# A change to a kernel

A Trainium2 kernel in raw Bass. Each change is traced through the code before it is run; then its result is given, and at the end why.

## The inputs

From the reference program:

~~~python
D_MODEL = 1024
BATCH = 1
SEQ = 128
DEPTH = 2
DEC_BATCH = 1
DEC_SEQ = 2048
PAST_LEN = 256
GRID_W = 64
N_MIXERS = 2
N_ATTN_LAYERS = (DEPTH + 1) // 2
N_MLSTM_LAYERS = DEPTH // 2
HEAD_DIM = 64
N_HEADS = D_MODEL // HEAD_DIM
N_KV_HEADS = N_HEADS // 4
GROUP = N_HEADS // N_KV_HEADS
WINDOW = 128
QBLK = 128
KWIN = QBLK + 2 * WINDOW
ROPE_BASE = 10000.0
ATTN_Q_DIM = N_HEADS * HEAD_DIM
ATTN_KV_DIM = N_KV_HEADS * HEAD_DIM
ATTN_IN_DIM = 2 * ATTN_Q_DIM + 2 * ATTN_KV_DIM
M_HEADS = 8
M_HD = D_MODEL // M_HEADS
M_DIM = M_HEADS * M_HD
M_CHUNK = 64
M_IN_DIM = 5 * M_DIM + 4 * M_HEADS
EPS = 1e-6
kernel_name = 'hybrid_dit_swa_mlstm_step'
_drawn_inputs = setup_inputs
def setup_inputs(seed: int = 0) -> dict:
    key = jax.random.key(seed)
    ks = jax.random.split(key, 24)
    def nrm(k, shape, s):
        return s * jax.random.normal(k, shape, dtype=jnp.float32)
    D = D_MODEL
    i_bias = nrm(ks[19], (N_MLSTM_LAYERS, 2, M_HEADS), 0.1)
    f_bias = 3.0 + nrm(ks[20], (N_MLSTM_LAYERS, 2, M_HEADS), 0.5)
    b_gates = jnp.stack([i_bias[:, 0], f_bias[:, 0], i_bias[:, 1], f_bias[:, 1]], axis=1).reshape(N_MLSTM_LAYERS, 4 * M_HEADS)
    return {
        'x_prompt': nrm(ks[0], (BATCH, SEQ, D), 1.0),
        'x_sample': nrm(ks[1], (DEC_BATCH, DEC_SEQ, D), 1.0),
        'cache_k': nrm(ks[2], (DEC_BATCH, N_ATTN_LAYERS, PAST_LEN, N_KV_HEADS, HEAD_DIM), 1.0),
        'cache_v': nrm(ks[3], (DEC_BATCH, N_ATTN_LAYERS, PAST_LEN, N_KV_HEADS, HEAD_DIM), 1.0),
        'state_C': nrm(ks[4], (DEC_BATCH, N_MLSTM_LAYERS, 2, M_HEADS, M_HD, M_HD), 0.5),
        'state_n': nrm(ks[5], (DEC_BATCH, N_MLSTM_LAYERS, 2, M_HEADS, M_HD), 0.5),
        'state_m': nrm(ks[6], (DEC_BATCH, N_MLSTM_LAYERS, 2, M_HEADS), 0.5),
        'c': nrm(ks[7], (DEC_BATCH, D), 1.0),
        'c_ctx': nrm(ks[8], (D,), 1.0),
        'attn_norm_w': 1.0 + nrm(ks[9], (N_ATTN_LAYERS, D), 0.02),
        'attn_ada_w': nrm(ks[10], (N_ATTN_LAYERS, D, 3 * D), 0.5 * D ** -0.5),
        'attn_ada_b': nrm(ks[11], (N_ATTN_LAYERS, 3 * D), 0.02),
        'attn_w_in': nrm(ks[12], (N_ATTN_LAYERS, D, ATTN_IN_DIM), D ** -0.5),
        'attn_sink': nrm(ks[13], (N_ATTN_LAYERS, N_HEADS), 0.5),
        'attn_w_out': nrm(ks[14], (N_ATTN_LAYERS, ATTN_Q_DIM, D), ATTN_Q_DIM ** -0.5),
        'mlstm_norm_w': 1.0 + nrm(ks[15], (N_MLSTM_LAYERS, D), 0.02),
        'mlstm_ada_w': nrm(ks[16], (N_MLSTM_LAYERS, D, 3 * D), 0.5 * D ** -0.5),
        'mlstm_ada_b': nrm(ks[17], (N_MLSTM_LAYERS, 3 * D), 0.02),
        'mlstm_w_in': nrm(ks[18], (N_MLSTM_LAYERS, D, M_IN_DIM), D ** -0.5),
        'mlstm_b_gates': b_gates,
        'mlstm_w_out': nrm(ks[21], (N_MLSTM_LAYERS, M_DIM, D), M_DIM ** -0.5),
        'final_norm_w': 1.0 + nrm(ks[22], (D,), 0.02),
    }
def setup_inputs(seed=0):
    import zlib
    import numpy as np
    out = dict(_drawn_inputs(seed))
    spreads = {}
    factors = {'state_m': 11.548,
     'attn_norm_w': 2.898,
     'attn_sink': 64.0,
     'final_norm_w': 21.443,
     'cache_k': 8.0,
     'cache_v': 8.0,
     'state_C': 3.294,
     'state_n': 3.922}
    for name, (base, spread) in spreads.items():
        noise = np.random.default_rng([zlib.crc32(name.encode()), seed]).standard_normal(out[name].shape)
        drawn = base * np.exp(spread * noise) if base else spread * noise
        out[name] = __import__('jax').numpy.asarray(drawn.astype(out[name].dtype))
    for name, factor in factors.items():
        out[name] = (out[name] * factor).astype(out[name].dtype)
    return out
~~~

## The kernel

This version passes the check below. Parts that the changes do not touch are left out, as marked.

~~~python
from contextlib import ExitStack
import concourse.bass as bass
from concourse import mybir
F32 = mybir.dt.float32
F32R = mybir.dt.float32r
BF16 = mybir.dt.bfloat16
ALU = mybir.AluOpType
ACT = mybir.ActivationFunctionType
AX = mybir.AxisListType
ds = bass.ds
P = 128
D = 1024
KT = D // P
SAMPLE = 2048
NS = SAMPLE // P
CTX = NS
NT = NS + 1
T = NT * P
PAST = 256
HD = 64
# ... lines 21 to 27 left out
NG = len(GROUPS)
KPAD = PAST
KLAT = KPAD + P
KREQ = KLAT + SAMPLE + P
KCOLS = KREQ + P
VT_LAT = KLAT // P
VT_REQ = KREQ // P
VTILES = KCOLS // P
# ... lines 36 to 47 left out
def settle(E, eng):
    eng.sem_inc(E.s_tick, 1)
class NormTranspose:
    def __init__(self, E, ctx, layer, src, src_ready):
        nc = E.nc
        self.E, self.layer, self.src, self.src_ready = E, layer, src, src_ready
        sb = lambda n, s, d=F32: ctx.enter_context(nc.sbuf_tensor(f"{n}{layer}", s, d))
        sem = lambda n: E.semaphore(f"{n}{layer}")
# ... lines 56 to 69 left out
        self.bank = [E.bank[4:6], E.bank[6:8]]
# ... lines 71 to 76 left out
    def act_stats(self, eng, n, j):
        self.src_ready(eng, n, j)
        eng.wait_ge(self.s_tp, free(n))
        eng.activation(self.xn[j][:, :], self.src[j][:, :], ACT.Square,
                       accum_out=self.ss[:, j:j + 1]).then_inc(self.s_sq, 1)
        eng.wait_ge(self.s_sq, over(n))
        eng.wait_ge(self.s_rs, free(n))
        eng.activation(self.std[:, j:j + 1], self.ss[:, j:j + 1], ACT.Sqrt,
                       bias=self.E.eps[:, 0:1], scale=1.0 / D).then_inc(self.s_std, 1)
# ... lines 86 to 102 left out
    def act_modulate(self, eng, n, j, cond):
        E, l = self.E, self.layer
        eng.wait_ge(self.s_tp, over(n))
        eng.wait_ge(self.s_lo, free(n))
        for k in range(4):
            last = eng.activation(self.htmp[j][:, k, :], self.bank[j][0][:, k * P:(k + 1) * P],
                                  ACT.Identity, bias=E.hshift[:, l, cond, k:k + 1],
                                  scale=E.hscale[:, l, cond, k:k + 1])
        last.then_inc(self.s_ha, 1)
    def dve_modulate(self, eng, n, j, cond):
        E, l = self.E, self.layer
# ... lines 114 to 128 left out
def phase_pre(E):
    nc = E.nc
    with ExitStack() as ctx:
        sb = lambda n, s, d=F32: ctx.enter_context(nc.sbuf_tensor(n, s, d))
        sem = lambda n: E.semaphore(n)
# ... lines 134 to 159 left out
        with nc.Block() as block:
# ... lines 161 to 289 left out
            def _(pe):
                pe.sem_inc(N.s_tp, 2)
                pe.wait_ge(s_const, 96)
                pe.transpose(vecps[:, 0:48], vecrows[:, :], E.ident[0:48, 0:48]).then_inc(s_vec, 1)
# ... lines 294 to 300 left out
                for n in range(12):
# ... lines 302 to 304 left out
                    if c < 4:
# ... lines 306 to 311 left out
                        if c == 3:
                            pe.wait_ge(s_adause, n + 1)
                            pe.sem_inc(s_modpe, 1)
                    else:
# ... lines 316 to 322 left out
                        pe.sem_inc(s_adause, 1)
                pe.wait_ge(s_ckc, 1)
                pair_loop(pe, lambda n, j, i, last: N.pe_transpose(pe, n, j))
class Projection:
    def __init__(self, E, ctx, tag, blocks_per_iter):
        nc = E.nc
        self.E, self.B = E, blocks_per_iter
        sb = lambda n, s, d=F32: ctx.enter_context(nc.sbuf_tensor(f"{tag}_{n}", s, d))
        sem = lambda n: E.semaphore(f"{tag}_{n}")
# ... lines 332 to 339 left out
    def sp_load(self, sp, n, pieces):
        sp.wait_ge(self.s_lo, n * 2)
        settle(self.E, sp)
        for c0, src in pieces:
            w = src.shape[-1]
            sp.dma_start(self.raw[:, :, c0:c0 + w], src).then_inc(self.s_raw, 16)
# ... lines 346 to 358 left out
    def pe_unit(self, pe, n, g, bank):
        E = self.E
# ... lines 361 to 372 left out
        if g == NG - 1:
            pe.wait_ge(self.s_unit, n * NG + g + 1)
            pe.sem_inc(self.s_used, 1)
def phase_attn(E):
    nc = E.nc
    SWAP = [(p + 16) % 32 for p in range(32)]
    with ExitStack() as ctx:
# ... lines 380 to 394 stand in the diff
        negm = sb("negm", [P, 2, 2])
        rsum = sb("rsum", [P, 2, 2])
        sarg = sb("sarg", [P, 2, 2])
        esink = sb("esink", [P, 2, 2])
        den = sb("den", [P, 2, 2])
        rden = sb("rden", [P, 2, 2])
        kvout = sb("kvout", [P, 2, HD])
        J = Projection(E, ctx, "attn", 5)
        s_cs = [sem(f"rotary_loaded{b}") for b in range(2)]
        (s_shuf, s_cos, s_rope, s_gexp, s_gden, s_release, s_kdup, s_vT, s_vS, s_kvo, s_kvst, s_ckl, s_cvl,
         s_const, s_pad, s_sin) = (sem(x) for x in (
            "shuffled", "times_cos", "rotated", "gate_exp", "gate_denominator", "proj_bank_free", "k_doubled",
# ... lines 407 to 420 stand in the diff
            return t0 * P, lat * P, (t1 - t0) * P - lat * P
        with nc.Block() as block:
            @block.sync
            def _(sp):
                sp.dma_start(sink[:, :], E.a["attn_sink"].partition_broadcast(P)).then_inc(s_const, 16)
                with sp.Fori(0, NKV) as kv:
                    rope = 0
                    def load_weights(m):
                        if kinds[m] == "kv":
                            pieces = [(0, w_in[:, :, ds(kv * HD + 2 * D, HD)]),
                                      (HD, w_in[:, :, ds(kv * HD + 2 * D + NKV * HD, HD)])]
                        else:
                            col = (0 if kinds[m] == "q" else D) + (m - 1) // 2 * P
                            pieces = [(0, w_in[:, :, ds(kv * (2 * P) + col, P)])]
                        J.sp_load(sp, kv * 5 + m, pieces)
                    load_weights(0)
                    for m, kind in enumerate(kinds):
                        if m < 4:
                            load_weights(m + 1)
                        if kind == "kv":
                            sp.wait_ge(s_S, kv * (2 * NU))
# ... lines 442 to 450 stand in the diff
                                b = rope % 2
                                if rope >= 2:
                                    sp.wait_ge(s_rope, kv * ROPES + rope - 1)
                                else:
# ... lines 455 to 457 left out
                        if kind == "kv":
                            sp.wait_ge(s_kvo, kv * 2 + 2)
                            settle(E, sp)
                            with nc.allow_non_contiguous_dma(reason="rows of one head"):
                                sp.dma_start(E.new_k[:, ds(kv * HD, HD)], kvout[:, 0, :]).then_inc(s_kvst, 16)
                                sp.dma_start(E.new_v[:, ds(kv * HD, HD)], kvout[:, 1, :]).then_inc(s_kvst, 16)
                        if kind == "g":
                            sub = m // 2 - 1
                            sp.wait_ge(s_og, kv * (2 * NT) + (sub + 1) * NT)
                            sp.dma_start(E.ogT_dram[ds(kv * 2 + sub, 1), :, :].rearrange("a p t -> (a p) t"), gT[:, :]).then_inc(s_ogst, 16)
                sp.wait_ge(s_ogst, 16 * 2 * NKV)
                sp.wait_ge(s_kvst, 32 * NKV)
            @block.gpsimd
# ... lines 471 to 478 stand in the diff
                    for m, kind in enumerate(kinds):
# ... lines 480 to 485 stand in the diff
                            t0, wl, wc = lat_ctx(g)
                            b = rope % 2
                            if g == NG - 1:
                                J.pool_hi(pool, kv * 5 + m + 1, kv * 6 + m + 3)
                            pool.wait_ge(s_shuf, kv * ROPES + rope + 1)
                            pool.wait_ge(s_cos, kv * ROPES + rope + 1)
                            prod = pool.tensor_tensor(shuf[b][0:rows, 0:wl], shuf[b][0:rows, 0:wl],
                                                      cs[b][0:rows, 1, 0:wl], ALU.mult)
# ... lines 494 to 499 left out
            def _(act):
                act.wait_ge(s_const, 16)
                act.mul(nsink[:, :], sink[:, :], -1.0).then_inc(s_const, 1)
                with act.Fori(0, NKV) as kv:
                    for g in range(NG):
                        t0, wl, wc = lat_ctx(g)
                        act.wait_ge(s_rope, kv * ROPES + g + 1)
                        if wc:
                            act.wait_ge(s_release, kv * (5 * NG) + NG)
                        ins = act.copy(kT[HD:P, KLAT + t0:KLAT + t0 + wl], kT[0:HD, KLAT + t0:KLAT + t0 + wl])
                        if wc:
# ... lines 511 to 525 stand in the diff
                    act.copy(kvout[:, 0, :], E.bank[7][:, 0:HD]).then_inc(s_kvo, 1)
                    act.copy(kvout[:, 1, :], E.bank[6][:, 0:HD]).then_inc(s_kvo, 1)
                    for sub in range(2):
                        for g in range(NG):
# ... lines 530 to 535 left out
                            act.activation(gexp[e][:, 0:w], E.bank[u % 4][:, 0:w], ACT.Exp, scale=-1.0).then_inc(s_gexp, 1)
                        base = kv * (2 * NU) + sub * NU
                        bbase = kv * (2 * NT) + sub * NT
                        def sink_exp(b):
# ... lines 540 to 568 stand in the diff
                def rope_unit(kv, rope, u, rows, dst, off, req, g):
                    t0, wl, wc = lat_ctx(g)
                    b = rope % 2
                    bank = E.bank[u % 4]
                    dve.wait_ge(J.s_unit, kv * (5 * NG) + u + 1)
                    dve.wait_ge(s_rope, kv * ROPES + (rope - 1 if rope >= 2 else 0))
                    settle(E, dve)
                    dve.stream_shuffle(shuf[b][0:rows, 0:wl], bank[0:rows, 0:wl], SWAP).then_inc(s_shuf, 1)
                    dve.wait_ge(s_cs[b], kv * (16 * (8 - b)) + 16 * (rope // 2 + 1))
                    ins = dve.tensor_tensor(dst[0:rows, off + t0:off + t0 + wl], bank[0:rows, 0:wl],
                                            cs[b][0:rows, 0, 0:wl], ALU.mult)
# ... lines 580 to 583 left out
                with dve.Fori(0, NKV) as kv:
                    J.dve_lo(dve, kv * 5)
                    rope = 0
                    for m, kind in enumerate(kinds):
                        for g in range(NG):
# ... lines 589 to 594 left out
                            if kind == "kv":
                                if g == 0:
                                    dve.wait_ge(s_ogst, kv * 32)
                                    dve.wait_ge(s_S, kv * (2 * NU))
                                rope_unit(kv, rope, u, HD, kT, KLAT, KREQ, g)
                                dve.tensor_copy(gT[HD:P, tok], E.bank[u % 4][HD:P, 0:w]).then_inc(s_release, 1)
                                rope += 1
                            elif kind == "q":
                                if g == 0 and m == 3:
                                    dve.wait_ge(s_S, kv * (2 * NU) + NU)
                                ins = rope_unit(kv, rope, u, P, qT, 0, CTX * P, g)
                                if lat_ctx(g)[2]:
                                    ins.then_inc(s_release, 1)
                                else:
                                    dve.wait_ge(s_cos, kv * ROPES + rope + 1)
                                    dve.sem_inc(s_release, 1)
                                rope += 1
                            else:
# ... lines 613 to 615 left out
                                if g == 0 and m == 4:
                                    dve.wait_ge(s_ogst, kv * 32 + 16)
                                k = kv * (2 * NG) + (m // 2 - 1) * NG + g
                                dve.wait_ge(s_gexp, k + 1)
                                dve.tensor_scalar(gexp[e][:, 0:w], gexp[e][:, 0:w], 1.0, None, ALU.add).then_inc(s_gden, 1)
                                dve.wait_ge(s_gden, 2 * k + 1)
                                dve.reciprocal(gexp[e][:, 0:w], gexp[e][:, 0:w]).then_inc(s_gden, 1)
                                dve.wait_ge(s_gden, 2 * k + 2)
                                dve.tensor_tensor(gT[:, tok], E.bank[u % 4][:, 0:w], gexp[e][:, 0:w], ALU.mult).then_inc(s_release, 1)
                        if m not in (2, 4):
                            continue
                        sub = m // 2 - 1
                        base = kv * (2 * NU) + sub * NU
                        bbase = kv * (2 * NT) + sub * NT
                        def softmax_max(w):
# ... lines 631 to 638 stand in the diff
                            dve.tensor_scalar(negm[:, b % 2, hh:hh + 1], mx[:, w % 2:w % 2 + 1], -(HD ** -0.5),
                                              nsink[:, ds(head, 1)], ALU.mult, ALU.min).then_inc(s_nm, 1)
                            if hh == 1:
                                dve.wait_ge(s_nm, base + w + 1)
                                dve.wait_ge(s_es, bbase + (b - 1 if b >= 2 else 0))
# ... lines 644 to 679 stand in the diff
                pe.wait_ge(s_pad, 4)
                with pe.Fori(0, NKV) as kv:
                    for m, kind in enumerate(kinds):
                        for g in range(NG):
# ... lines 684 to 686 left out
                            if u < 4 and m == 0:
                                pe.wait_ge(s_p, kv * (2 * NU))
                            if m == 3:
                                pe.wait_ge(s_p, kv * (2 * NU) + NU)
                            J.pe_unit(pe, kv * 5 + m, g, E.bank[u % 4])
                        if kind == "kv":
                            pe.wait_ge(s_release, kv * (5 * NG) + NG)
                            pe.wait_ge(s_og, kv * (2 * NT))
                            pe.wait_ge(s_pTc, kv * (2 * NU))
                            pe.wait_ge(s_pTc2, kv * (2 * NU))
                            settle(E, pe)
                            for r, (a, z) in enumerate(VGROUPS):
                                for t in range(a, z):
                                    ins = pe.transpose(E.bank[4 + r][:, (t - a) * HD:(t - a + 1) * HD],
                                                       gT[HD:P, t * P:(t + 1) * P], E.ident[HD:P, HD:P])
                                ins.then_inc(s_vT, 1)
                            pe.wait_ge(s_kdup, kv * NG + NG)
                            pe.transpose(E.bank[7][:, 0:P], kT[:, KREQ:KREQ + P], E.ident[:, :]).then_inc(s_vT, 1)
# ... lines 705 to 707 left out
                        base = kv * (2 * NU) + sub * NU
                        bbase = kv * (2 * NT) + sub * NT
                        pe.wait_ge(s_rope, kv * ROPES + NG * (2 + sub))
                        pe.wait_ge(s_release, kv * (5 * NG) + NG * (m + 1))
                        if sub == 0:
                            pe.wait_ge(s_kdup, kv * NG + NG)
# ... lines 714 to 720 stand in the diff
                                pe.wait_ge(s_p, base + w - 1)
# ... lines 722 to 775 stand in the diff
    with ExitStack() as ctx:
        sb = lambda n, s, d=F32: ctx.enter_context(nc.sbuf_tensor(f"{n}_out{layer}", s, d))
        sem = lambda n: E.semaphore(f"{n}_out{layer}")
        w = sb("w", [P, KT, D])
# ... lines 780 to 785 left out
        s_og = [sem(f"og_loaded{j}") for j in range(2)]
# ... lines 787 to 806 left out
        with nc.Block() as block:
            @block.sync
            def _(sp):
# ... lines 810 to 813 left out
                def tile(n, j, i, last):
                    sp.wait_ge(s_oglo if last_layer else s_y, free(n))
                    settle(E, sp)
                    with nc.allow_non_contiguous_dma(reason="512-byte rows"):
                        sp.dma_start(og[j][:, :, :], E.ogT_dram[:, :, ds(n * P, P)].rearrange("k p t -> p k t")).then_inc(s_og[j], 16)
# ... lines 819 to 822 left out
                    if last_layer:
                        src = E.x1_dram[ds(n * P, P), :]
                    else:
                        src = E.a["x_prompt"][0] if last else E.x_tile(n)
                    sp.dma_start(xb[j][:, :], src).then_inc(s_x[j], 16)
# ... lines 828 to 834 left out
            def _(pool):
                pool.sem_inc(s_x1, 2)
                if last_layer:
                    pool.sem_inc(s_oghi, 2)
# ... lines 839 to 841 left out
                else:
                    pool.sem_inc(N.s_hi, 2)
                def tile(n, j, i, last):
                    if last_layer:
                        pool.wait_ge(s_og[j], i * 16 + 16)
# ... lines 847 to 856 left out
            def _(act):
                if last_layer:
                    act.sem_inc(s_sq, 2)
                    act.sem_inc(s_std, 2)
                else:
                    N.credits_act(act)
                def tile(n, j, i, last):
                    residual_ready(act, n, j)
                    if not last_layer:
                        act.dma_start(E.x1_dram[ds(n * P, P), :], xb[j][:, :]).then_inc(s_st[j], 16)
# ... lines 867 to 871 left out
                    act.activation(y[j][:, :], xb[j][:, :], ACT.Square, accum_out=ss[:, j:j + 1]).then_inc(s_sq, 1)
                    act.wait_ge(s_sq, over(n))
                    act.wait_ge(s_rs, free(n))
                    act.activation(std[:, j:j + 1], ss[:, j:j + 1], ACT.Sqrt, bias=E.eps[:, 0:1],
                                   scale=1.0 / D).then_inc(s_std, 1)
                    act.wait_ge(s_xn, over(n))
                    act.dma_start(E.out_prompt if last else E.out_sample[ds(n * P, P), :], y[j][:, :]).then_inc(s_st[j], 16)
# ... lines 879 to 949 left out
ROWS = 64
# ... lines 951 to 953 left out
def phase_gates(E):
    nc = E.nc
    with ExitStack() as ctx:
        sb = lambda n, s, d=F32: ctx.enter_context(nc.sbuf_tensor(f"gt_{n}", s, d))
        sem = lambda n: E.semaphore(f"gt_{n}")
        raw, w_hi, w_lo = sb("w", [P, KT, P]), sb("w_hi", [P, KT, P], F32R), sb("w_lo", [P, KT, P], F32R)
        bias = sb("bias", [P, 1])
# ... lines 961 to 968 left out
        with nc.Block() as block:
# ... lines 970 to 1031 left out
            def _(act):
                act.wait_ge(s_w, 128)
                for g, (t0, t1) in enumerate(GROUPS):
                    act.wait_ge(s_unit, g + 1)
                    act.wait_ge(s_spread, g)
                    act.activation(nat4[:, 0:(t1 - t0) * P], E.bank[g][:, 0:(t1 - t0) * P], ACT.Identity,
                                   bias=bias[:, 0:1]).then_inc(s_nat, 1)
# ... lines 1039 to 1053 left out
            def _(dve):
# ... lines 1055 to 1106 left out
                for q in range(3):
                    dve.wait_ge(s_tr, q + 1)
                    for x in range(3):
                        n = min(8, NT - 8 * x)
                        src = E.bank[(3 * q + x) % 8][:, 0:n * ROWS].rearrange("p (c d y) -> p c d y", d=2, y=32)
                        ins = dve.tensor_copy(E.cols[:, 8 * x:8 * x + n, q, :, :], src[:, :, :, 0:MH])
                    ins.then_inc(s_col, 1)
def phase_mlstm(E):
    nc = E.nc
    E1 = MHD + 1
    with ExitStack() as ctx:
        sb = lambda n, s, d=F32: ctx.enter_context(nc.sbuf_tensor(f"m_{n}", s, d))
        sem = lambda n: E.semaphore(f"m_{n}")
        kT, qT, gT = sb("kT", [P, T]), sb("qT", [P, T]), sb("gT", [P, T])
# ... lines 1121 to 1123 left out
        gexp = sb("gexp", [P, 512])
# ... lines 1125 to 1139 left out
        (s_E, s_qw, s_W, s_S, s_P, s_num, s_den, s_rec, s_part, s_hm, s_hT, s_og, s_ogst) = (sem(x) for x in (
            "exponent", "q_weighted", "weights", "scores", "products", "num_done", "den", "recip", "part",
            "h_ready", "h_turned", "gated", "stored"))
# ... lines 1143 to 1145 left out
        NU = 5 * NG
# ... lines 1147 to 1150 left out
        with nc.Block() as block:
# ... lines 1152 to 1203 left out
            def _(act):
                with act.Fori(0, MH) as h:
                    def evac(u):
# ... lines 1207 to 1209 left out
                        src = E.bank[u % 4][:, 0:w]
# ... lines 1211 to 1246 left out
                    for s in range(NT + 1):
# ... lines 1248 to 1254 left out
                        if c >= 0:
                            act.wait_ge(s_rec, h * NT + c + 1)
                            act.wait_ge(s_hm, h * NT + max(c - 1, 0))
                            act.activation(part[c % 2][:, :], E.bank[2 + c % 2][:, 0:MHD], ACT.Copy,
                                           scale=rec[c % 2][:, 0:1]).then_inc(s_part, 1)
# ... lines 1260 to 1331 left out
            def _(pe):
                pe.sem_inc(J.s_used, 2)
                pe.wait_ge(s_ones, 1)
                with pe.Fori(0, MH) as h:
# ... lines 1336 to 1348 left out
                    pe.wait_ge(s_og, h * NT)
# ... lines 1350 to 1355 left out
                    for s in range(NT + 1):
                        if 2 * NG + s < NU:
                            unit(2 * NG + s)
                        if s < NT:
# ... lines 1360 to 1363 left out
                            pe.transpose(E.bank[4 + s % 2][:, 0:P], kT[:, s * P:(s + 1) * P], E.ident[:, :]).then_inc(s_kT, 1)
# ... lines 1365 to 1375 left out
                    for s in range(NT + 2):
                        if s < NT:
# ... lines 1378 to 1380 left out
                            pe.matmul(E.bank[s % 2][:, 0:P], kT[:, tok], qT[:, tok], start=True, stop=True).then_inc(s_S, 1)
                        c = s - 1
                        if 0 <= c < NT:
# ... lines 1384 to 1390 left out
                            for d in range(2):
                                out = E.bank[2 + c % 2][:, d * E1:(d + 1) * E1]
                                ins = pe.matmul(out, bc[c % 3][:, d, :], v1[:, c, :], start=True, stop=(c == CTX),
                                                skip_group_check=True)
                                if c < CTX:
                                    ins = pe.matmul(out, bc[c % 3][:, 2 + d, :], CC[:, d, c + d, :], start=False, stop=True,
                                                    skip_group_check=True)
                            ins.then_inc(s_num, 1)
                        c = s - 2
                        if c >= 0:
                            pe.wait_ge(s_hm, h * NT + c + 1)
                            if c >= 2:
                                pe.wait_ge(s_og, h * NT + c - 1)
                            pe.transpose(E.bank[4 + c % 2][:, 0:P], hm[c % 2][:, :], E.ident[:, :]).then_inc(s_hT, 1)
def build(nc, a, outs, phases=("pre", "attn", "out0", "gates", "mlstm", "out1"), debug=None):
    E = Env()
    E.nc, E.a = nc, a
    (E.out_prompt, E.out_sample, new_k, new_v, E.new_C, E.new_n, E.new_m) = outs
    E.out_prompt = E.out_prompt[0]
    E.out_sample = E.out_sample[0]
    E.new_k = new_k[0, 0].rearrange("s h d -> s (h d)")
    E.new_v = new_v[0, 0].rearrange("s h d -> s (h d)")
    E.cache_v = a["cache_v"][0, 0].rearrange("(t p) h d -> p t (h d)", p=P)
    E.x_tile = lambda n: a["x_sample"][0, ds(n * P, P), :] if not isinstance(n, int) else a["x_sample"][0, n * P:(n + 1) * P, :]
    dram = lambda n, s: nc.dram_tensor(n, s, F32, kind="Internal").ap()
    E.gates_dram = dram("gate_rows", [2, 2, D])
    E.ckt_dram = dram("cached_keys_turned", [P, NKV * PAST])
    E.ogT_dram = dram("gated_output", [KT, P, T])
    E.x1_dram = dram("layer0_output", [T, D])
    E.rows_dram = dram("gate_rows_mlstm", [MH, NT, 4, P])
    E.decay_dram = dram("decays", [2, MH, NT])
# ... lines 1422 to 1426 left out
    with ExitStack() as ctx:
        sb = lambda n, s, d=F32: ctx.enter_context(nc.sbuf_tensor(n, s, d))
        E.s_tick = ctx.enter_context(nc.semaphore("tick"))
# ... lines 1430 to 1433 left out
        E.semaphore = semaphore
        def run(phase, *args):
            phase(E, *args)
            nc.clear_and_free_semaphores(list(phase_semaphores))
            nc.all_engine_barrier()
# ... lines 1439 to 1445 stand in the diff
        E.hscale = sb("hscale", [P, 2, 2, KT])
        E.hshift = sb("hshift", [P, 2, 2, KT])
        with ExitStack() as c1:
# ... lines 1449 to 1458 stand in the diff
            if "out0" in phases:
                run(phase_out, 0)
            with ExitStack() as c2:
                E.causal = c2.enter_context(nc.sbuf_tensor("causal", [P, 2, P], F32))
                E.cols = c2.enter_context(nc.sbuf_tensor("gate_columns", [P, NT, 3, 2, MH], F32))
                E.decay = c2.enter_context(nc.sbuf_tensor("decay_factors", [P, 2, MH, NT], F32))
# ... lines 1465 to 1470 left out
_INS = ["x_prompt", "x_sample", "cache_k", "cache_v", "state_C", "state_n", "state_m", "c", "c_ctx",
# ... lines 1472 to 1474 left out
_OUTS = [(1, P, D), (1, SAMPLE, D), (1, 1, P, NKV, HD), (1, 1, P, NKV, HD),
         (1, 1, 2, MH, MHD, MHD), (1, 1, 2, MH, MHD), (1, 1, 2, MH)]
def shape_constants():
    import numpy as np
    f = np.float32
    q, j = np.arange(P)[:, None], np.arange(P)[None, :]
# ... lines 1481 to 1487 stand in the diff
    t = np.arange(SAMPLE)
    row, col = (t // 64).astype(f), (t % 64).astype(f)
    ar, ac = inv[:, None] * row[None, :], inv[:, None] * col[None, :]
    ang = np.concatenate([ar, ar, ac, ac] * 2, 0).astype(f)
    sign = np.concatenate([-np.ones(nf), np.ones(nf)] * 4)[:, None].astype(f)
    rotary = np.stack([np.cos(ang), np.sin(ang) * sign], 1).astype(f)
    return {"ident": np.eye(P, dtype=f), "window_mask": window, "causal_mask": causal, "rotary": rotary}
def kernel(**inputs):
    import numpy as np
# ... lines 1497 to 1499 left out
    arrays = {k: np.ascontiguousarray(inputs[k]) for k in _INS}
# ... lines 1501 to 1506 left out
~~~

## The check

Each version is built for the chip and then run in the instruction-level simulator with its race detector on. The run must end, and the outputs must be finite and agree with the reference within bounds. A version can fail by a data race, a semaphore race, a deadlock, NaN or inf, wrong values, a read of memory that it has not written, or a refusal by the build. The simulator fills memory that was never written with NaN and refuses most reads of bytes that still belong to an earlier tile. The race detector takes semaphore waits and drains, with what follows from them, as order. Queue order serves between TensorE's matmuls and transposes, except in the row-tile case below; on another engine it does not order a compute instruction's write after an earlier compute instruction's read, whatever the distance. It also counts as data races, when nothing orders them, two engines on one PSUM bank and 32-partition quadrant, reads included; two matmuls from different row tiles of one tiling mode into one bank and quadrant; and two Pool instructions in which different Q7 cores both read or both write the same 16 partitions, the cores being counted from each operand's start partition. A wait on an engine's compute instruction covers its earlier compute instructions. Most reads of SBUF or PSUM bytes last written under another tensor's name are refused, padding included.

## Change 1, to the kernel above

~~~diff
--- before.py
+++ after.py
@@ -380,15 +380,14 @@
         sb = lambda n, s, d=F32: ctx.enter_context(nc.sbuf_tensor(n, s, d))
         sem = lambda n: E.semaphore(n)
         kT = sb("kT", [P, KCOLS])
-        vS = sb("vS", [P, VTILES, HD])
+        vS = sb("vS", [P, VTILES, 2, HD])
         qT = sb("qT", [P, T])
         gT = sb("gT", [P, T])
         cs = [sb(f"cs{b}", [P, 2, 512]) for b in range(2)]
         shuf = [sb(f"shuf{b}", [P, 512]) for b in range(2)]
-        gexp = [sb(f"gexp{b}", [P, 512]) for b in range(2)]
-        prob = [sb(f"prob{b}", [P, 640]) for b in range(2)]
-        probT = [sb(f"probT{b}", [P, 640]) for b in range(2)]
-        o_sb = [sb(f"o_sb{b}", [P, P]) for b in range(2)]
+        prob = [sb(f"prob{b}", [P, 640]) for b in range(4)]
+        gexp = prob[0:2]
+        probT = [sb(f"probT{b}", [P, 5, 2, P]) for b in range(2)]
         sink = sb("sink", [P, NHEAD])
         nsink = sb("nsink", [P, NHEAD])
         mx = sb("mx", [P, 2])
@@ -407,14 +406,17 @@
             "v_turned", "v_stored", "kv_out_ready", "kv_out_stored", "cached_k_loaded", "cached_v_loaded",
             "sink_loaded", "pads_zero", "times_sin"))
         s_pTc2 = sem("probsT_last_ready")
-        (s_S, s_mx, s_nm, s_p, s_pT, s_pTc, s_pv, s_sarg, s_es, s_den, s_rd, s_on, s_oT, s_og, s_ogst) = (
-            sem(x) for x in ("scores", "row_max", "neg_max", "probs", "probs_turned", "probsT_ready", "pv_done",
-                             "sink_minus_max", "sink_exp", "denominator", "recip_den", "o_normalised", "o_turned",
+        (s_S, s_mx, s_nm, s_p, s_pn, s_pT, s_pTc, s_pv, s_sarg, s_es, s_den, s_rd, s_og, s_ogst) = (
+            sem(x) for x in ("scores", "row_max", "neg_max", "probs", "probs_normalised", "probs_turned",
+                             "probsT_ready", "pv_done", "sink_minus_max", "sink_exp", "denominator", "recip_den",
                              "o_gated", "o_stored"))
         w_in = E.a["attn_w_in"][0].rearrange("(k p) m -> p k m", p=P)
         NU = 2 * NT
         kinds = ["kv", "q", "g", "q", "g"]
         ROPES = 3 * NG
+        def scores_of(w):
+            pair = E.PS[:, 2 * (w % 2):2 * (w % 2) + 2, :].rearrange("p a n -> p (a n)")
+            return pair[:, 256:896] if w // 2 < CTX else pair[:, 512:512 + P]
         def lat_ctx(g):
             t0, t1 = GROUPS[g]
             lat = min(t1, NS) - t0
@@ -442,9 +444,10 @@
                             settle(E, sp)
                             with nc.allow_non_contiguous_dma(reason="rows of one head"):
                                 sp.dma_start(kT[:, 0:PAST], E.ckt_dram[:, ds(kv * PAST, PAST)]).then_inc(s_ckl, 16)
-                                sp.wait_ge(s_pv, kv * (2 * NU))
+                                sp.wait_ge(s_pv, kv * (2 * NT))
                                 settle(E, sp)
-                                sp.dma_start(vS[:, 0:2, :], E.cache_v[:, :, ds(kv * HD, HD)]).then_inc(s_cvl, 16)
+                                for copy in range(2):
+                                    sp.dma_start(vS[:, 0:2, copy, :], E.cache_v[:, :, ds(kv * HD, HD)]).then_inc(s_cvl, 16)
                         if kind != "g":
                             for g in range(NG):
                                 t0, wl, wc = lat_ctx(g)
@@ -471,8 +474,8 @@
             def _(pool):
                 pool.memset(kT[:, KPAD:KPAD + P], 0.0).then_inc(s_pad, 1)
                 pool.memset(kT[:, KREQ - P:KREQ], 0.0).then_inc(s_pad, 1)
-                pool.memset(vS[:, KPAD // P, :], 0.0).then_inc(s_pad, 1)
-                pool.memset(vS[:, KREQ // P - 1, :], 0.0).then_inc(s_pad, 1)
+                pool.memset(vS[:, KPAD // P, :, :], 0.0).then_inc(s_pad, 1)
+                pool.memset(vS[:, KREQ // P - 1, :, :], 0.0).then_inc(s_pad, 1)
                 with pool.Fori(0, NKV) as kv:
                     rope = 0
                     J.pool_hi(pool, kv * 5, kv * 6 + 2)
@@ -480,6 +483,14 @@
                         if kind == "g":
                             if m < 4:
                                 J.pool_hi(pool, kv * 5 + m + 1, kv * 6 + m + 3)
+                            base = kv * (2 * NU) + (m // 2 - 1) * NU
+                            bbase = kv * (2 * NT) + (m // 2 - 1) * NT
+                            for w in range(NU):
+                                b, hh = w // 2, w % 2
+                                pool.wait_ge(s_rd, bbase + b + 1)
+                                settle(E, pool)
+                                x = prob[w % 4][:, 0:(640 if b < CTX else P)]
+                                pool.tensor_scalar(x, x, rden[:, b % 2, hh:hh + 1], None, ALU.mult).then_inc(s_pn, 1)
                             continue
                         rows, dst, off = (HD, kT, KLAT) if kind == "kv" else (P, qT, 0)
                         for g in range(NG):
@@ -511,15 +522,16 @@
                             act.copy(kT[HD:P, KREQ:KREQ + P], kT[0:HD, KREQ:KREQ + P]).then_inc(s_kdup, 1)
                         else:
                             ins.then_inc(s_kdup, 1)
-                    act.wait_ge(s_pv, kv * (2 * NU))
+                    act.wait_ge(s_pv, kv * (2 * NT))
                     for r, (a, z) in enumerate(VGROUPS):
                         act.wait_ge(s_vT, kv * 4 + r + 1)
                         n_lat = min(z, NS) - a
                         src = E.bank[4 + r][:, 0:(z - a) * HD].rearrange("p (t d) -> p t d", d=HD)
+                        twice = lambda x, n: x.unsqueeze(2).to_broadcast([P, n, 2, HD])
                         if n_lat:
-                            ins = act.copy(vS[:, VT_LAT + a:VT_LAT + a + n_lat, :], src[:, 0:n_lat, :])
+                            ins = act.copy(vS[:, VT_LAT + a:VT_LAT + a + n_lat, :, :], twice(src[:, 0:n_lat, :], n_lat))
                         if z > NS:
-                            ins = act.copy(vS[:, VT_REQ, :], src[:, CTX - a, :])
+                            ins = act.copy(vS[:, VT_REQ:VT_REQ + 1, :, :], twice(src[:, CTX - a:CTX - a + 1, :], 1))
                         ins.then_inc(s_vS, 1)
                     act.wait_ge(s_kvst, kv * 32)
                     act.wait_ge(s_vT, kv * 4 + 4)
@@ -540,29 +552,29 @@
                             act.wait_ge(s_sarg, bbase + b + 1)
                             act.activation(esink[:, b % 2, :], sarg[:, b % 2, :], ACT.Exp).then_inc(s_es, 1)
                         def pT_copy(w):
+                            b, hh = w // 2, w % 2
                             act.wait_ge(s_pT, base + w + 1)
-                            act.wait_ge(s_pv, base + (w - 1 if w >= 2 else 0))
-                            act.copy(probT[w % 2][:, 512:640], E.bank[5][:, 0:P]).then_inc(s_pTc2, 1)
-                        for w in range(NU + 1):
-                            if w < NU:
+                            if b < CTX:
+                                act.wait_ge(s_pv, bbase + (b - 1 if b >= 2 else 0))
+                                act.copy(probT[b % 2][:, 3:5, hh, :],
+                                         E.bank[5][:, 0:2 * P].rearrange("p (t q) -> p t q", t=2)).then_inc(s_pTc2, 1)
+                            else:
+                                act.sem_inc(s_pTc2, 1)
+                        for s in range(NU + 3):
+                            if s < NU:
+                                w = s
                                 b, hh = w // 2, w % 2
                                 act.wait_ge(s_nm, base + w + 1)
-                                act.wait_ge(s_pT, base + (w - 1 if w >= 2 else 0))
+                                act.wait_ge(s_pT, base + (w - 3 if w >= 4 else 0))
                                 act.wait_ge(s_den, bbase + (b - 1 if b >= 2 else 0))
-                                s0, s1 = E.bank[2 * (w % 2)], E.bank[2 * (w % 2) + 1]
-                                acc = rsum[:, b % 2, hh:hh + 1]
-                                if b < CTX:
-                                    act.activation(prob[w % 2][:, :].rearrange("p (a n) -> p a n", a=2),
-                                                   E.s_pair(w % 2), ACT.Exp, bias=negm[:, b % 2, hh:hh + 1],
-                                                   scale=HD ** -0.5, accum_out=acc).then_inc(s_p, 1)
-                                else:
-                                    act.activation(prob[w % 2][:, 0:P], s0[:, 0:P], ACT.Exp,
-                                                   bias=negm[:, b % 2, hh:hh + 1], scale=HD ** -0.5,
-                                                   accum_out=acc).then_inc(s_p, 1)
+                                n = 640 if b < CTX else P
+                                act.activation(prob[w % 4][:, 0:n], scores_of(w), ACT.Exp,
+                                               bias=negm[:, b % 2, hh:hh + 1], scale=HD ** -0.5,
+                                               accum_out=rsum[:, b % 2, hh:hh + 1]).then_inc(s_p, 1)
                                 if hh == 1:
                                     sink_exp(b)
-                            if w >= 1:
-                                pT_copy(w - 1)
+                            if s >= 3:
+                                pT_copy(s - 3)
             @block.vector
             def _(dve):
                 dve.wait_ge(s_const, 17)
@@ -631,8 +643,7 @@
                             b, hh = w // 2, w % 2
                             head = kv * 4 + (2 * sub + hh)
                             dve.wait_ge(s_S, base + w + 1)
-                            src = E.s_pair(w % 2) if b < CTX else E.bank[2 * (w % 2)][:, 0:P]
-                            dve.tensor_reduce(mx[:, w % 2:w % 2 + 1], src, AX.XY if b < CTX else AX.X, ALU.max).then_inc(s_mx, 1)
+                            dve.tensor_reduce(mx[:, w % 2:w % 2 + 1], scores_of(w), AX.X, ALU.max).then_inc(s_mx, 1)
                             dve.wait_ge(s_mx, base + w + 1)
                             dve.wait_ge(s_p, base + (2 * b - 2 if b >= 2 else 0))
                             dve.wait_ge(s_sarg, bbase + (b - 1 if b >= 2 else 0))
@@ -644,36 +655,36 @@
                                 dve.tensor_tensor(sarg[:, b % 2, :], negm[:, b % 2, :],
                                                   sink[:, ds(kv * 4 + 2 * sub, 2)], ALU.add).then_inc(s_sarg, 1)
                         def pT_copy(w):
+                            b, hh = w // 2, w % 2
                             dve.wait_ge(s_pT, base + w + 1)
-                            dve.wait_ge(s_pv, base + (w - 1 if w >= 2 else 0))
-                            n = 4 if w // 2 < CTX else 1
-                            dve.tensor_copy(probT[w % 2][:, 0:n * P], E.bank[4][:, 0:n * P]).then_inc(s_pTc, 1)
-                        def finish(b):
+                            dve.wait_ge(s_pv, bbase + (b - 1 if b >= 2 else 0))
+                            n = 3 if b < CTX else 1
+                            dve.tensor_copy(probT[b % 2][:, 0:n, hh, :],
+                                            E.bank[4][:, 0:n * P].rearrange("p (t q) -> p t q", t=n)).then_inc(s_pTc, 1)
+                        def denominators(b):
                             p = b % 2
                             dve.wait_ge(s_p, base + 2 * b + 2)
                             dve.wait_ge(s_es, bbase + b + 1)
                             dve.tensor_tensor(den[:, p, :], rsum[:, p, :], esink[:, p, :], ALU.add).then_inc(s_den, 1)
                             dve.wait_ge(s_den, bbase + b + 1)
+                            dve.wait_ge(s_pn, base + (2 * b - 2 if b >= 2 else 0))
                             dve.reciprocal(rden[:, p, :], den[:, p, :]).then_inc(s_rd, 1)
-                            dve.wait_ge(s_rd, bbase + b + 1)
-                            dve.wait_ge(s_pv, base + 2 * b + 2)
-                            dve.wait_ge(s_oT, bbase + (b - 1 if b >= 2 else 0))
-                            dve.tensor_tensor(o_sb[p][:, :].rearrange("q (h d) -> q h d", h=2),
-                                              E.bank[6][:, p * P:(p + 1) * P].rearrange("q (h d) -> q h d", h=2),
-                                              rden[:, p, :].unsqueeze(2).to_broadcast([P, 2, HD]), ALU.mult).then_inc(s_on, 1)
                         def gate(b):
-                            dve.wait_ge(s_oT, bbase + b + 1)
-                            g = gT[:, b * P:(b + 1) * P]
-                            dve.tensor_tensor(g, E.bank[7][:, 0:P], g, ALU.mult).then_inc(s_og, 1)
-                        for s in range(NU + 6):
+                            dve.wait_ge(s_pv, bbase + b + 1)
+                            for hh in range(2):
+                                g = gT[HD * hh:HD * hh + HD, b * P:(b + 1) * P]
+                                ins = dve.tensor_tensor(g, E.bank[6 + b % 2][HD * hh:HD * hh + HD, hh * P:(hh + 1) * P],
+                                                        g, ALU.mult)
+                            ins.then_inc(s_og, 1)
+                        for s in range(NU + 5):
                             if s < NU:
                                 softmax_max(s)
-                            if 1 <= s <= NU:
-                                pT_copy(s - 1)
-                            if s >= 3 and s % 2 == 1 and (s - 3) // 2 < NT:
-                                finish((s - 3) // 2)
-                            if s >= 5 and s % 2 == 1 and (s - 5) // 2 < NT:
-                                gate((s - 5) // 2)
+                            if s >= 2 and s % 2 == 0 and (s - 2) // 2 < NT:
+                                denominators((s - 2) // 2)
+                            if 3 <= s < NU + 3:
+                                pT_copy(s - 3)
+                            if s >= 6 and s % 2 == 0:
+                                gate((s - 6) // 2)
             @block.tensor
             def _(pe):
                 pe.sem_inc(J.s_used, 2)
@@ -714,7 +725,7 @@
                             pe.wait_ge(s_vS, kv * 3 + 3)
                             pe.wait_ge(s_kvo, kv * 2 + 2)
                             pe.wait_ge(s_ckl, kv * 16 + 16)
-                            pe.wait_ge(s_cvl, kv * 16 + 16)
+                            pe.wait_ge(s_cvl, kv * 32 + 32)
                         def scores(w):
                             b, hh = w // 2, w % 2
                             if w >= 2:
@@ -722,54 +733,42 @@
                             r = slice(HD * hh, HD * hh + HD)
                             q = qT[r, b * P:(b + 1) * P]
                             s0, s1 = E.bank[2 * (w % 2)], E.bank[2 * (w % 2) + 1]
-                            mm = lambda out, k0, n, start: pe.matmul(out, q, kT[r, k0:k0 + n], start=start, stop=True,
-                                                                     skip_group_check=True)
                             if b == CTX:
-                                mm(s0[:, 0:P], KREQ, P, True).then_inc(s_S, 1)
+                                pe.matmul(s1[:, 0:P], q, kT[r, KREQ:KREQ + P], start=True, stop=True).then_inc(s_S, 1)
                                 return
                             mask = 0 if b == 0 else 2 if b == NS - 1 else 1
-                            mm(s0[:, 0:P], KLAT + (b - 1) * P, P, True)
-                            mm(s0[:, P:2 * P], KLAT + (b + 1) * P, P, False)
-                            mm(s0[:, 256:320], 0, 64, False)
-                            pe.matmul(s0[:, 0:2 * P], E.identb[:, :], E.wmask[:, mask, :], start=False, stop=True,
-                                      skip_group_check=True)
-                            mm(s1[:, 0:192], 64, 192, True)
-                            mm(s1[:, 192:320], KLAT + b * P, P, False).then_inc(s_S, 1)
+                            k0 = KLAT + (b - 1) * P
+                            pe.matmul(s0[:, 256:512], q, kT[r, 0:PAST], start=True, stop=True)
+                            pe.matmul(s1[:, 0:3 * P], q, kT[r, k0:k0 + 3 * P], start=True, stop=False)
+                            pe.matmul(s1[:, 0:3 * P], E.identb[:, :], E.wmask[:, mask, :], start=False,
+                                      stop=True).then_inc(s_S, 1)
                         def turn(w):
                             b = w // 2
-                            pe.wait_ge(s_p, base + w + 1)
+                            pe.wait_ge(s_pn, base + w + 1)
                             if w >= 1:
                                 pe.wait_ge(s_pTc, base + w)
                                 pe.wait_ge(s_pTc2, base + w)
                             for t in range(5 if b < CTX else 1):
-                                out = E.bank[4][:, t * P:(t + 1) * P] if t < 4 else E.bank[5][:, 0:P]
-                                ins = pe.transpose(out, prob[w % 2][:, t * P:(t + 1) * P], E.ident[:, :])
+                                out = E.bank[4 + t // 3][:, (t % 3) * P:(t % 3 + 1) * P]
+                                ins = pe.transpose(out, prob[w % 4][:, t * P:(t + 1) * P], E.ident[:, :])
                             ins.then_inc(s_pT, 1)
-                        def pv(w):
-                            b, hh = w // 2, w % 2
-                            pe.wait_ge(s_pTc, base + w + 1)
-                            pe.wait_ge(s_pTc2, base + w + 1)
-                            pe.wait_ge(s_on, bbase + b)
-                            out = E.bank[6][:, (b % 2) * P + hh * HD:(b % 2) * P + (hh + 1) * HD]
-                            tiles = [VT_LAT + b - 1, VT_LAT + b + 1, 0, 1, VT_LAT + b] if b < CTX else [VT_REQ]
+                        def pv(b):
+                            pe.wait_ge(s_pTc, base + 2 * b + 2)
+                            pe.wait_ge(s_pTc2, base + 2 * b + 2)
+                            pe.wait_ge(s_og, bbase + (b - 1 if b >= 2 else 0))
+                            tiles = [0, 1] + [VT_LAT + b + x for x in (-1, 0, 1)] if b < CTX else [VT_REQ]
                             for t, v in enumerate(tiles):
-                                ins = pe.matmul(out, probT[w % 2][:, t * P:(t + 1) * P], vS[:, v, :],
-                                                start=(t == 0), stop=(t == len(tiles) - 1), skip_group_check=True)
+                                ins = pe.matmul(E.bank[6 + b % 2][:, 0:2 * P], vS[:, v, :, :].rearrange("p a d -> p (a d)"),
+                                                probT[b % 2][:, t, :, :].rearrange("p h q -> p (h q)"),
+                                                start=(t == 0), stop=(t == len(tiles) - 1))
                             ins.then_inc(s_pv, 1)
-                        def turn_o(b):
-                            pe.wait_ge(s_on, bbase + b + 1)
-                            if b >= 1:
-                                pe.wait_ge(s_og, bbase + b)
-                            pe.transpose(E.bank[7][:, 0:P], o_sb[b % 2][:, :], E.ident[:, :]).then_inc(s_oT, 1)
-                        for s in range(NU + 5):
+                        for s in range(NU + 4):
                             if s < NU:
                                 scores(s)
-                            if 1 <= s <= NU:
-                                turn(s - 1)
-                            if 2 <= s <= NU + 1:
-                                pv(s - 2)
-                            if s >= 4 and s % 2 == 0 and (s - 4) // 2 < NT:
-                                turn_o((s - 4) // 2)
+                            if s >= 5 and s % 2 == 1:
+                                pv((s - 5) // 2)
+                            if 3 <= s < NU + 3:
+                                turn(s - 3)
 def phase_out(E, layer):
     nc = E.nc
     last_layer = layer == 1
@@ -1439,7 +1438,6 @@
             phase_semaphores.clear()
         E.PS = ctx.enter_context(nc.psum_tensor("psum", [P, 8, 512], F32))
         E.bank = [E.PS[:, b, :] for b in range(8)]
-        E.s_pair = lambda p: E.PS[:, 2 * p:2 * p + 2, 0:320]
         E.ident = sb("ident", [P, P])
         E.eps = sb("eps", [P, 1])
         E.one = sb("one", [P, 1])
@@ -1449,10 +1447,10 @@
             E.h_hi = c1.enter_context(nc.sbuf_tensor("h_hi", [P, KT, T], F32R))
             E.h_lo = c1.enter_context(nc.sbuf_tensor("h_lo", [P, KT, T], F32R))
             with ExitStack() as c2:
-                E.wmask = c2.enter_context(nc.sbuf_tensor("wmask", [P, 3, 2 * P], BF16))
+                E.wmask = c2.enter_context(nc.sbuf_tensor("wmask", [P, 3, 3 * P], BF16))
                 E.identb = c2.enter_context(nc.sbuf_tensor("identb", [P, P], BF16))
                 with ExitStack() as c3:
-                    E.wmaskf = c3.enter_context(nc.sbuf_tensor("wmaskf", [P, 3, 2 * P], F32))
+                    E.wmaskf = c3.enter_context(nc.sbuf_tensor("wmaskf", [P, 3, 3 * P], F32))
                     run(phase_pre)
                 if "attn" in phases:
                     run(phase_attn)
@@ -1481,7 +1479,8 @@
     prev = np.where(j >= q, 0, -BIG).astype(f)
     nxt = np.where(j <= q, 0, -BIG).astype(f)
     none = np.full((P, P), -BIG, f)
-    window = np.stack([np.concatenate(x, 1) for x in ((none, nxt), (prev, nxt), (prev, none))], 1)
+    own = np.zeros((P, P), f)
+    window = np.stack([np.concatenate(x, 1) for x in ((none, own, nxt), (prev, own, nxt), (prev, own, none))], 1)
     causal = np.stack([np.where(q <= j, 0, BIG), np.where(q >= j, 0, BIG)], 1).astype(f)
     nf = HD // 4
     inv = (f(10000.0) ** (-np.arange(nf, dtype=f) / f(nf))).astype(f)
~~~

### Trace

1. The hunks in order.
- Buffers: `vS` becomes [P,21,2,64]; `prob` has four 640-column buffers, `gexp` aliases `prob[0:2]`, `probT` is two [P,5,2,P], and `o_sb` goes.
- Semaphores: `s_pn` is new, `s_on` and `s_oT` go. `scores_of` views a bank pair flat.
- SP: two cached-V DMAs (`s_cvl` 32 per kv), with the `s_pv` count now 2*NT.
- Pool: wider memsets, plus a normalising `tensor_scalar` per w on `prob[w % 4]`.
- ACT: V is copied twice by broadcast, exp uses four slots, bank 5 copy takes tiles 3 and 4, lag is 3.
- DVE: reduce over `scores_of`, `denominators`, bank 4 copy of 3 tiles, `gate` from banks 6/7.
- PE: three matmuls per score, one PV group per block.
- Setup: `wmask` is 384 wide and `s_pair` goes.

2. Score layout. The pair has 1024 columns; [256:896] is bank 2x columns 256..511 and bank 2x+1 columns 0..383. PE writes `s0[:, 256:512]` and `s1[:, 0:3*P]`, 640 columns, all read. Context reads [512:640], which is `s1[:, 0:P]`, as written. For b=0, k0=256, the zeroed pad; for b=15, k0+384 = 384+1792+384 = 2560 = KREQ. The mask is (prev, own, next), the key order. The start=True matmul in s1 covers the same 384 columns that the mask matmul adds to, and s0 is another bank, so no `first_mm` clears live bits. Heads use w%2 = hh, so row tiles 0 and 64 stay in different bank pairs.

3. PV algebra. The stationary operand is `vS[:, v]` as 128 keys x (a d), moving is `probT[:, t]` as keys x (h q), N=256. Output rows 64a+d, columns 128h+q. `gate` takes rows 64hh with columns 128hh, the diagonal blocks, and writes gT rows 64hh. Tiles `[0, 1]` then b-1, b, b+1 match the probability order. Both `vS` copies are written: pads by memset, cache by the `for copy in range(2)` DMAs, the rest by the `twice` copies. Values agree.

4. Operands. Pool's new `tensor_scalar` touches only `prob` and `rden`, both SBUF. `twice` has three free dimensions with a zero step on a source. The DVE gate takes one PSUM input and one SBUF input, both starting at 0 or 64. ACT and DVE write SBUF here. Nothing illegal appears.

5. Space, in bytes per partition. h_hi and h_lo are 139264; kT 10752, vS 10752, qT and gT 17408, cs 8192, shuf 4096, prob 10240, probT 10240. That makes 210944. Sink, maxima, statistics and kvout add about 860; ident, identb, wmask, hscale, hshift and small ones about 3400. Projection buffers are left out; one raw, one hi and one lo would be 12288, total about 227500. The old version on the same count is about 216200, already above 208 KiB, yet it passes, so the builder's limit must be higher; 224 KiB is 229376. Under single buffering it fits with about 1.9 KB left. Double hi/lo would not fit, but the two initial credits on `J.s_used` suggest single buffers. The sum cannot be closed from printed lines; it remains a risk.

6. Does the pipeline start? PE step 3 `turn(0)` needs `s_pn` base+1, Pool needs `s_rd` 1, DVE gives it in step 2 after `s_p` base+2 and `s_es` 1, both from ACT step 1. `exp(4)` needs `s_pT` base+1, from PE step 3. PE step 4 `turn(1)` needs both copies of w=0, in ACT and DVE step 3. PE step 5 `pv(0)` needs copies of w=1, in step 4 of each. DVE step 6 `gate(0)` needs `pv(0)`. `pv(2)` at step 9 needs `s_og` bbase+1, already given. The middle repeats this.

7. The end. `denominators(16)` is at s=34, `turn(33)` and both copies at s=36, `pv(16)` at s=37 of range 38, `gate(16)` at s=38 of range 39. Counts per sub: 34 for `s_pn`, `s_pT`, `s_pTc`, `s_pTc2`, and 17 for `s_pv`, `s_rd`, `s_og`. The kv waits `kv * (2 * NT)` on `s_pv` agree with this.

8. Pool blocking. At m=2 `pool_hi` for unit 3 precedes the loop and needs only loaded weights and finished projections; rotation for m=3 follows the loop, and PE starts m=3 after sub 0. At m=4 nothing else is pending. No cycle is formed by printed lines.

9. Slots. `exp(w)` waits `s_pT` base+w-3, so turn(w-4) has finished. Pool's read of w has `s_rd`, which follows `s_p` base+2b+2. `rden` is rewritten only after `s_pn` base+2b-2. `probT[b%2]` waits on `s_pv` for b-2 on both engines.

10. The removed `dve.wait_ge(s_rd, ...)` raises a question: `den[:, p]` is rewritten after `reciprocal(b-2)` read it, and DVE queue order does not cover this. For b=2, at step 6, DVE step 5 waited in `pT_copy(2)` for `s_pT` base+3; turn(2) waited for `s_pn` base+3, Pool for `s_rd` bbase+2. That chain covers reciprocals 0 and 1. In general step 2b+1 covers b-1.

11. The alias. ACT writes gexp of the next sub after `pT_copy(33)` waited `s_pT` base+34, so PE and Pool are finished with `prob`. Conversely, `exp(0)` waits `s_nm` base+1, issued by DVE after its last gexp read, and a wait on a DVE compute instruction covers its earlier compute instructions. The tensor name is the same for both uses.

12. Banks. turn writes bank 4 (t 0..2) and bank 5 (t 3, 4), each read by one engine, and waits for both copies. turn(0) of sub 1 has no `s_pTc` wait, but `pv(16)` of sub 0 waited for all 34 of each. Banks 6/7: `pv` waits `s_og` of b-2; kvout reads are covered by `s_kvo`; at the kv start PE waits `s_og` kv*34. This meets the Trainium skill's PSUM rule of guarding by bank and quadrant.

13. `act.sem_inc(s_pTc2, 1)` for w=32, 33: could it overtake copy 31? It follows a wait on turn(32), and turn(32) itself waited for `s_pTc2` base+32. The increments cannot change places, and turn(33) likewise separates 32 from 33.

14. gT: gate's product reads data written by DVE, ordered through `s_release`, PE's scores and `s_pv`. The SP store waits `s_og`, raised by the second half, which covers the first.

15. Weighing. No ordering, arithmetic or liveness fault is found. The riskiest new access is ACT's gexp write over `prob[0:2]`, closed by `act.wait_ge(s_pT, base + w + 1)` at w=33. The remaining doubt is SBUF space in the unprinted Projection. The forecast is a pass.

Verdict before the run: it passes the check (chance of passing: 82 in 100).

### Result

The version passed the check.

## Why change 1 passed

A near version was refused by the build:

~~~text
AssertionError: ran out of SBUF while allocating tensor attn_w_lo (dt.float32r[128, 8, 128]); need 4096B, have 704B (base=228640, top=229344)
  line 1435, in run: phase(E, *args)
  line 401, in phase_attn: J = Projection(E, ctx, "attn", 5)
  line 334, in __init__: self.lo = sb("w_lo", [P, KT, P], F32R)
  line 330, in <lambda>: sb = lambda n, s, d=F32: ctx.enter_context(nc.sbuf_tensor(f"{tag}_{n}", s, d))
~~~

From that version to this one:

~~~diff
--- before.py
+++ after.py
@@ -386,6 +386,6 @@
         cs = [sb(f"cs{b}", [P, 2, 512]) for b in range(2)]
         shuf = [sb(f"shuf{b}", [P, 512]) for b in range(2)]
-        gexp = [sb(f"gexp{b}", [P, 512]) for b in range(2)]
         prob = [sb(f"prob{b}", [P, 640]) for b in range(4)]
+        gexp = prob[0:2]
         probT = [sb(f"probT{b}", [P, 5, 2, P]) for b in range(2)]
         sink = sb("sink", [P, NHEAD])
~~~

The tightest place is SBUF. `vS` doubles to 10752 bytes per partition, `prob` goes to 10240 for four buffers, `probT` to 10240, and `wmask` widens to 384 columns. The near version kept `gexp` as two separate [P, 512] F32 tensors, which is 4096 bytes. It was refused at `attn_w_lo`: "need 4096B, have 704B (base=228640, top=229344)". With `gexp = prob[0:2]` those 4096 bytes vanish, so `w_lo` starts at 224544 and ends at 228640, with 704 bytes over. The deciding rule, from the message, is that every live tensor must end at or below 229344.

The alias makes new hazards, which the waits close. Before the next gate units, ACT's `act.wait_ge(s_pT, base + w + 1)` in `pT_copy`, at w=33, means that `turn(33)` has finished. PE had waited `pe.wait_ge(s_pn, base + w + 1)` before it, so Pool's normalising is finished too. In the other direction, exp writes `prob` only after `s_nm`, which DVE raises after its last `gexp` read of those gate units. That a wait on one compute instruction covers the engine's earlier compute instructions is the checker's stated rule. The chip was not run.

The trace in hindsight. The forecast was right. Steps 9 to 12 decided the ordering by following the waits back to the reused bytes and banks: step 10 through `s_pT`, `s_pn` and `s_rd`, step 12 through `s_pTc`, `s_pTc2`, `s_og` and `s_kvo`; step 11 closed the alias. Step 5 is false in two values: "224 KiB is 229376", taken as the limit, where the message gives top=229344; and "about 1.9 KB left", where 228640 is taken after `w_lo`, leaving 704 bytes. Its "about 227500" is a sum of tensor sizes, 1140 bytes below the address 228640. Step 5 also rested on left-out lines and guessed single `hi` and `lo` buffers; the message shows `w_lo` as one [128, 8, 128] tensor, and the pass settles that the whole set fits.

To carry over. When attention buffers are widened and one tensor is made an alias of another to pay for it, add the space against the builder's own top in bytes, then trace both directions of the reuse: last reader of the old use to first writer of the new, and back.
